# A change to a kernel

A Trainium2 kernel in Tile. Each change is traced through the code before it is run; then its result is given, and at the end why.

## The inputs

From the reference program:

~~~python
D_MODEL = 1024
BATCH = 1
SEQ = 256
DEPTH = 2
EPS = 1e-6
GM_WIDTH = 512
GM_GROUPS = 4
GM_GROUP_DIM = GM_WIDTH // GM_GROUPS
GM_CHUNK = 128
SSM_INNER = 1024
SSM_HEAD_DIM = 64
SSM_HEADS = SSM_INNER // SSM_HEAD_DIM
SSM_GROUPS = 2
SSM_STATE = 128
SSM_CONV = 4
SSM_CONV_DIM = SSM_INNER + 2 * SSM_GROUPS * SSM_STATE
SSM_CHUNK = 128
DA_HEADS = 4
DA_HEAD_DIM = 64
DA_V_DIM = 2 * DA_HEAD_DIM
DA_QK_WIDTH = DA_HEADS * 2 * DA_HEAD_DIM
DA_WIDTH = DA_HEADS * DA_V_DIM
ROPE_DIM = DA_HEAD_DIM // 4
ROPE_THETA = 500000.0
Q_BLOCK = 128
N_BRANCH = 3
IN_SIZES = (GM_WIDTH, GM_WIDTH, SSM_INNER, SSM_CONV_DIM, SSM_HEADS, DA_QK_WIDTH, DA_QK_WIDTH, DA_WIDTH, N_BRANCH * D_MODEL)
IN_DIM = sum(IN_SIZES)
FFN_DIM = 2816
FFN_CONV = 3
kernel_name = 'hybrid_gmlp_ssd_diffattn_block'
_drawn_inputs = setup_inputs
def setup_inputs(seed: int = 0) -> dict:
    key = jax.random.key(seed)
    ks = jax.random.split(key, 32)
    f32 = jnp.float32
    L = DEPTH
    def nrm(k, shape, scale):
        return jax.random.normal(k, shape, f32) * scale
    def gain(k, shape):
        return 1.0 + 0.05 * jax.random.normal(k, shape, f32)
    dt_init = jnp.exp(jax.random.uniform(ks[9], (L, SSM_HEADS), f32, math.log(1e-3), math.log(1e-1)))
    return {
        'x': nrm(ks[0], (BATCH, SEQ, D_MODEL), 1.0),
        'attn_norm_g': gain(ks[1], (L, D_MODEL)),
        'w_in': nrm(ks[2], (L, D_MODEL, IN_DIM), D_MODEL ** -0.5),
        'gm_v_norm_g': gain(ks[3], (L, GM_WIDTH)),
        'gm_w_s': nrm(ks[4], (L, GM_GROUPS, GM_CHUNK, GM_CHUNK), GM_CHUNK ** -0.5),
        'gm_b_s': 1.0 + 0.1 * jax.random.normal(ks[5], (L, GM_GROUPS, GM_CHUNK), f32),
        'ssm_conv_w': nrm(ks[6], (L, SSM_CONV_DIM, SSM_CONV), SSM_CONV ** -0.5),
        'ssm_conv_b': nrm(ks[7], (L, SSM_CONV_DIM), 0.02),
        'ssm_dt_bias': dt_init + jnp.log(-jnp.expm1(-dt_init)),
        'ssm_a_log': jnp.log(jax.random.uniform(ks[10], (L, SSM_HEADS), f32, 1.0, 16.0)),
        'ssm_d': gain(ks[11], (L, SSM_HEADS)),
        'ssm_norm_g': gain(ks[12], (L, SSM_INNER)),
        'da_q_norm_g': gain(ks[13], (L, DA_HEAD_DIM)),
        'da_k_norm_g': gain(ks[14], (L, DA_HEAD_DIM)),
        'da_lambda': nrm(ks[15], (L, 4, DA_HEAD_DIM), 0.1),
        'da_subln_g': gain(ks[16], (L, DA_V_DIM)),
        'w_branch_a': nrm(ks[17], (L, GM_WIDTH, D_MODEL), GM_WIDTH ** -0.5),
        'w_branch_b': nrm(ks[18], (L, SSM_INNER, D_MODEL), SSM_INNER ** -0.5),
        'w_branch_c': nrm(ks[19], (L, DA_WIDTH, D_MODEL), DA_WIDTH ** -0.5),
        'w_out': nrm(ks[20], (L, D_MODEL, D_MODEL), D_MODEL ** -0.5),
        'ffn_norm_g': gain(ks[21], (L, D_MODEL)),
        'ffn_w_up': nrm(ks[22], (L, D_MODEL, 2 * FFN_DIM), D_MODEL ** -0.5),
        'ffn_conv_w': nrm(ks[23], (L, 2 * FFN_DIM, FFN_CONV), FFN_CONV ** -0.5),
        'ffn_conv_b': nrm(ks[24], (L, 2 * FFN_DIM), 0.02),
        'ffn_w_down': nrm(ks[25], (L, FFN_DIM, D_MODEL), FFN_DIM ** -0.5),
    }
def setup_inputs(seed=0):
    import zlib
    import numpy as np
    out = dict(_drawn_inputs(seed))
    spreads = {}
    factors = {'gm_v_norm_g': 4.051,
     'ssm_conv_b': 3.29,
     'da_q_norm_g': 2.686,
     'da_lambda': 6.266,
     'ffn_conv_b': 3.185,
     'ssm_d': 2.742,
     'da_subln_g': 2.711}
    for name, (base, spread) in spreads.items():
        noise = np.random.default_rng([zlib.crc32(name.encode()), seed]).standard_normal(out[name].shape)
        drawn = base * np.exp(spread * noise) if base else spread * noise
        out[name] = jnp.asarray(drawn.astype(out[name].dtype))
    for name, factor in factors.items():
        out[name] = (out[name] * factor).astype(out[name].dtype)
    return out
~~~

## The kernel

This version passes the check below. Parts that the changes do not touch are left out, as marked.

~~~python
import math
from contextlib import ExitStack
import numpy as np
import concourse.bass as bass
import concourse.tile as tile
from concourse import mybir
from concourse._compat import with_exitstack
F32 = mybir.dt.float32
F32R = mybir.dt.float32r
BF16 = mybir.dt.bfloat16
AF = mybir.ActivationFunctionType
ALU = mybir.AluOpType
AX = mybir.AxisListType
PSUM = bass.MemoryType.PSUM
DRAM = bass.MemoryType.DRAM
P = 128
D = 1024
S = 256
L = 2
EPS = 1e-6
FFN = 2816
NFT = FFN // P
HEADS = 16
BLK = 2048
HB = 1024
NS4, NS2, NWB = 18, 7, 5
C_U, C_V, C_Z, C_XBC, C_DT, C_Q, C_K, C_DV, C_G = 0, 512, 1024, 2048, 3584, 3600, 4112, 4624, 5136
R_GMG, R_GMB, R_SSG, R_DTB, R_D, R_QK, R_SUB = 0, 512, 1024, 2048, 2064, 2080, 2208
R_N = 2336
PC_CW, PC_CB, PC_FW, PC_FB = 0, 48, 60, 60 + 6 * NFT
PC_N = PC_FB + 2 * NFT
G_N = 16
K_ID, K_TRI, K_NEG, K_CC, K_SS = 0, 128, 256, 384, 416
K_N = 448
def feat_block(w, c0, c1):
    a = w.reshape(8, P, -1)
    return np.stack([a[:, :, c : c + P].transpose(1, 0, 2) for c in (c0, c1)], 1).reshape(P, BLK)
def tok_blocks(w):
    k, n = w.shape
    a = w.reshape(k // 512, 4, P, n // 512, 512).transpose(3, 0, 2, 1, 4)
    return list(a.reshape(-1, P, BLK))
def out_blocks(w):
    a = w.reshape(2, 4, P, 2, 4, P).transpose(0, 3, 2, 4, 1, 5)
    return list(a.reshape(-1, P, BLK))
def down_blocks(w):
    return list(w.reshape(NFT // 2, 2, P, D).transpose(0, 2, 1, 3).reshape(-1, P, BLK))
def layer_stream(w_in, wa, wb, wc, w_out, w_up, w_down):
    out = []
    for c in (C_Q, C_K, C_DV):
        out += tok_blocks(w_in[:, c : c + 512])
    for j in range(6):
        out.append(feat_block(w_in, C_XBC + 256 * j, C_XBC + 256 * j + P))
    out += tok_blocks(w_in[:, C_Z : C_Z + 1024])
    out += tok_blocks(w_in[:, C_V : C_V + 512])
    for j in range(2):
        out.append(feat_block(w_in, C_U + 256 * j, C_U + 256 * j + P))
    for i, wx in ((0, wa), (2, wc), (1, wb)):
        for n in range(2):
            out += tok_blocks(w_in[:, C_G + 1024 * i + 512 * n : C_G + 1024 * i + 512 * (n + 1)])
            out += tok_blocks(wx[:, 512 * n : 512 * (n + 1)])
    out += out_blocks(w_out)
    up = [feat_block(w_up, P * j, FFN + P * j) for j in range(NFT)]
    down = down_blocks(w_down)
    for kind, j in ffn_order():
        out.append((up if kind == "up" else down)[j])
    return out
def ffn_order():
    order = []
    done = 0
    for j in range(NFT):
        order.append(("up", j))
        if j >= 3 and j % 2 == 1:
            order.append(("down", done))
            done += 1
    while done < NFT // 2:
        order.append(("down", done))
        done += 1
    return order
def bc(ap, n):
    return ap.unsqueeze(len(ap.shape)).to_broadcast([*ap.shape, n])
@with_exitstack
def block_kernel(ctx: ExitStack, tc: tile.TileContext, x, wstream, wdt, rows, prol, pcols, gains, gmw, consts, out):
    nc = tc.nc
    cpool = ctx.enter_context(tc.tile_pool(name="cpool", bufs=1))
    lpool = ctx.enter_context(tc.tile_pool(name="lpool", bufs=1))
    wpool = ctx.enter_context(tc.tile_pool(name="wpool", bufs=3))
    big = ctx.enter_context(tc.tile_pool(name="big", bufs=1))
    sm = ctx.enter_context(tc.tile_pool(name="sm", bufs=2))
    pspool = ctx.enter_context(tc.tile_pool(name="pspool", bufs=8, space=PSUM))
    dpool = ctx.enter_context(tc.tile_pool(name="dpool", bufs=2, space=DRAM))
    def ps(name):
        return pspool.tile([P, 512], F32, tag="ps", name=name)
    def s4(name, shape, dt=F32):
        return big.tile(shape, dt, tag="s4", name=name, bufs=NS4)
    def s2(name, shape, dt=F32):
        return sm.tile(shape, dt, tag="s2", name=name, bufs=NS2)
    x_sb = cpool.tile([P, 8, S], F32, name="x_sb")
    gcol = cpool.tile([P, L * G_N], F32, name="gcol")
    nc.scalar.dma_start(gcol, gains)
    for k in range(4):
        nc.scalar.dma_start(x_sb[:, 2 * k : 2 * k + 2, :], x[:, 2 * k : 2 * k + 2, :])
    cst = cpool.tile([P, K_N], F32, name="cst")
    nc.gpsimd.dma_start(cst, consts)
    ident = cst[:, K_ID : K_ID + P]
    tri = cst[:, K_TRI : K_TRI + P]
    cc = cst[:, K_CC : K_CC + 32].rearrange("p (i d) -> p i d", i=2)
    ssn = cst[:, K_SS : K_SS + 32].rearrange("p (i d) -> p i d", i=2)
    mhalf = cpool.tile([P, 32], F32, name="mhalf")
    nc.gpsimd.memset(mhalf, -0.5)
    ones = cpool.tile([P, 1], F32, name="ones")
    nc.gpsimd.memset(ones, 1.0)
    identb = cpool.tile([P, P], BF16, name="identb")
    negb = cpool.tile([P, P], BF16, name="negb")
    pr = cpool.tile([P, L, 272], F32, name="pr")
    lprod = cpool.tile([P, 2 * L, 64], F32, name="lprod")
    lsum = cpool.tile([P, L, 2], F32, name="lsum")
    lexp = cpool.tile([P, L, 2], F32, name="lexp")
    aneg = cpool.tile([P, L, HEADS], F32, name="aneg")
    neglam = cpool.tile([P, L], F32, name="neglam")
    def prologue():
        nc.vector.tensor_copy(identb, ident)
        nc.vector.tensor_copy(negb, cst[:, K_NEG : K_NEG + P])
        nc.gpsimd.dma_start(pr, prol.rearrange("(o l) f -> o l f", o=1).to_broadcast([P, L, 272]))
        for l in range(L):
            lv = pr[:, l, 0:256].rearrange("p (a b d) -> p a b d", a=2, b=2)
            nc.vector.tensor_tensor(lprod[:, 2 * l : 2 * l + 2, :], lv[:, :, 0, :], lv[:, :, 1, :], op=ALU.mult)
        nc.vector.tensor_reduce(lsum.rearrange("p l a -> p (l a)"), lprod, op=ALU.add, axis=AX.X)
        nc.scalar.activation(lexp, lsum, AF.Exp)
        nc.scalar.activation(aneg, pr[:, :, 256:272], AF.Exp)
        nc.vector.tensor_scalar(aneg, aneg, -1.0, None, op0=ALU.mult)
        nc.vector.tensor_tensor(neglam, lexp[:, :, 1], lexp[:, :, 0], op=ALU.subtract)
        for l in range(L):
            lam_init = 0.8 - 0.6 * math.exp(-0.3 * l)
            nc.vector.tensor_scalar(neglam[:, l : l + 1], neglam[:, l : l + 1], -lam_init, None, op0=ALU.add)
    stream = {"i": 0, "raw": None, "half": 0}
    def next_half():
        i, hf = stream["i"], stream["half"]
        if hf == 0:
            raw = wpool.tile([P, BLK], F32, tag="raw", name=f"raw{i}", bufs=3)
            if i == 0:
                for q in range(2):
                    nc.sync.dma_start(raw[:, q * HB : (q + 1) * HB], wstream[i, :, q * HB : (q + 1) * HB])
            else:
                nc.sync.dma_start(raw, wstream[i])
            stream["raw"] = raw
        src = stream["raw"][:, hf * HB : (hf + 1) * HB]
        hi = wpool.tile([P, HB], F32R, tag="whi", name=f"whi{i}_{hf}", bufs=NWB)
        lo = wpool.tile([P, HB], F32R, tag="wlo", name=f"wlo{i}_{hf}", bufs=NWB)
        nc.scalar.activation(hi, src, AF.Copy)
        nc.vector.tensor_tensor(lo, src, hi.bitcast(F32), op=ALU.subtract)
        if hf == 1:
            stream["i"] += 1
        stream["half"] = 1 - hf
        return hi, lo
    side = []
    def add_side(gen, rate):
        side.append([gen, rate, 0.0])
        return side[-1]
    def tick():
        for e in list(side):
            e[2] += e[1]
            while e[2] >= 1 and e in side:
                e[2] -= 1
                step(e)
    def step(e):
        try:
            next(e[0])
        except StopIteration:
            side.remove(e)
    def finish(e):
        while e in side:
            step(e)
    def mm3(o, a_hi, a_lo, b_hi, b_lo, start, stop):
        nc.tensor.matmul(o, a_hi, b_hi, start=start, stop=False)
        nc.tensor.matmul(o, a_hi, b_lo, start=False, stop=False)
        nc.tensor.matmul(o, a_lo, b_hi, start=False, stop=stop)
    def feat_half(o, h_hi, h_lo):
        whi, wlo = next_half()
        for k in range(8):
            ks = slice(k * P, (k + 1) * P)
            mm3(o, whi[:, ks], wlo[:, ks], h_hi[:, k, :], h_lo[:, k, :], k == 0, k == 7)
        tick()
    def tok_group(name, act, nk, evac, between=None):
        outs = [ps(f"{name}_{i}") for i in range(2)]
        for q in range(nk // 2):
            whi, wlo = next_half()
            for i in range(2):
                for kk in range(2):
                    k = 2 * q + kk
                    cs = slice(kk * 512, (kk + 1) * 512)
                    mm3(outs[i], *act(k, i), whi[:, cs], wlo[:, cs], k == 0, k == nk - 1)
                if k == nk - 1:
                    evac(i, outs[i])
            if between and q == 0:
                between()
            tick()
    def rsqrt_mean(src, n, scale, name):
        r = sm.tile([P, 32], F32, tag="rstd", name=name, bufs=4)
        nc.gpsimd.tensor_scalar(r[:, :n], src, scale, EPS, op0=ALU.mult, op1=ALU.add)
        r2 = sm.tile([P, 32], F32, tag="rstd2", name=name + "p", bufs=6)
        nc.gpsimd.tensor_tensor(r2[:, :n], r[:, :n], mhalf[:, :n], op=ALU.pow)
        return r2
    def split_T(dst_hi, dst_lo, src, scale=1.0):
        nc.scalar.activation(dst_hi, src, AF.Copy, scale=scale)
        if scale == 1.0:
            nc.vector.tensor_tensor(dst_lo, src, dst_hi.bitcast(F32), op=ALU.subtract)
        else:
            nc.vector.scalar_tensor_tensor(
                dst_lo, src, scale, dst_hi.bitcast(F32), op0=ALU.mult, op1=ALU.subtract
            )
    def transpose_split(src, dst, name, nk, scale=1.0):
        for b in range(nk // 4):
            t = ps(f"{name}_t{b}")
            for j in range(4):
                k = 4 * b + j
                nc.tensor.transpose(t[:, j * P : (j + 1) * P], src[:, k * P : (k + 1) * P], ident)
            split_T(*dst(4 * b, 4 * b + 4), t.rearrange("p (k t) -> p k t", k=4), scale)
    def into(hi, lo, i):
        ts = slice(i * P, (i + 1) * P)
        return lambda k0, k1: (hi[:, k0:k1, ts], lo[:, k0:k1, ts])
    def of(hi, lo):
        return lambda k, i: (hi[:, k, i * P : (i + 1) * P], lo[:, k, i * P : (i + 1) * P])
    def scaled_tile(k, g, h_hi, h_lo):
        gk = gcol[:, g + k : g + k + 1]
        nc.scalar.activation(h_hi[:, k, :], x_sb[:, k, :], AF.Identity, scale=gk)
        nc.vector.scalar_tensor_tensor(
            h_lo[:, k, :], x_sb[:, k, :], gk, h_hi[:, k, :].bitcast(F32), op0=ALU.mult, op1=ALU.subtract
        )
    def add_pair(b, o):
        xv = x_sb[:, 2 * b : 2 * b + 2, :]
        nc.vector.tensor_tensor(xv, o.rearrange("p (m t) -> p m t", m=2), xv, op=ALU.add)
    def norm_factors(name):
        t = ps(f"{name}_ss")
        for b in range(4):
            sq = s2(f"{name}_sq{b}", [P, 2, S])
            nc.scalar.activation(sq, x_sb[:, 2 * b : 2 * b + 2, :], AF.Square)
            for i in range(2):
                for kk in range(2):
                    nc.tensor.matmul(
                        t[:, 4 * i + b : 4 * i + b + 1], sq[:, kk, i * P : (i + 1) * P], ones, start=kk == 0, stop=kk == 1
                    )
        ss = sm.tile([P, 2], F32, tag="nss", name=f"{name}_s", bufs=2)
        nc.vector.tensor_reduce(ss, t[:, 0:8].rearrange("p (i b) -> p i b", i=2), op=ALU.add, axis=AX.X)
        r = rsqrt_mean(ss, 2, 1.0 / D, f"{name}_r")
        t2 = ps(f"{name}_rb")
        for i in range(2):
            nc.tensor.matmul(
                t2[:, i * P : (i + 1) * P], r[:, i : i + 1].to_broadcast([P, P]), ident, start=True, stop=True
            )
        row = sm.tile([P, S], F32, tag="rrow", name=f"{name}_row", bufs=1)
        nc.vector.tensor_copy(row, t2[:, 0:S])
        rh = sm.tile([P, 2], F32, tag="rhalf", name=f"{name}_rh", bufs=2)
        nc.vector.tensor_scalar(rh, r[:, 0:2], 0.5, None, op0=ALU.mult)
        return r, rh, row
    def hT_pair(name):
        return (
            big.tile([P, 8, S], F32R, tag="hThi", name=name + "_hi", bufs=1),
            big.tile([P, 8, S], F32R, tag="hTlo", name=name + "_lo", bufs=1),
        )
    hT = hT_pair("h0")
    for k in range(8):
        scaled_tile(k, 0, *hT)
    for l in range(L):
        lam_init = 0.8 - 0.6 * math.exp(-0.3 * l)
        h_hi, h_lo = hT
        h_act = of(h_hi, h_lo)
        nf = {}
        qk = [s4(f"qk{l}_{i}", [P, D]) for i in range(2)]
        va = s4(f"va{l}", [P, 2, 512])
        def evac_qk(c0):
            def f(i, o):
                nc.scalar.activation(qk[i][:, c0 : c0 + 512], o, AF.Identity, scale=nf["r"][:, i : i + 1])
            return f
        def factors():
            nf["r"], nf["rh"], nf["row"] = norm_factors(f"an{l}")
        tok_group(f"q{l}", h_act, 8, evac_qk(0), factors)
        r_in, rh_in, row_in = nf["r"], nf["rh"], nf["row"]
        pc = lpool.tile([P, PC_N], F32, tag="pcols", name=f"pc{l}", bufs=2)
        nc.gpsimd.dma_start(pc, pcols[l])
        rw = lpool.tile([P, R_N], F32, tag="rows", name=f"rows{l}", bufs=1)
        nc.gpsimd.dma_start(rw, rows[l : l + 1, :].to_broadcast([P, R_N]))
        wd = lpool.tile([P, 8, HEADS], F32, tag="wdt", name=f"wdt{l}", bufs=1)
        nc.gpsimd.dma_start(wd, wdt[l])
        gw = lpool.tile([P, 4, P], F32, tag="gmw", name=f"gmw{l}", bufs=1)
        nc.gpsimd.dma_start(gw, gmw[l])
        nc.gpsimd.tensor_tensor(gw, gw, tri.unsqueeze(1).to_broadcast([P, 4, P]), op=ALU.mult)
        if l == 0:
            prologue()
        sub_g = lpool.tile([P, P], F32, tag="subg", name=f"subg{l}", bufs=1)
        nc.vector.tensor_scalar(sub_g, rw[:, R_SUB : R_SUB + P], 1.0 - lam_init, None, op0=ALU.mult)
        wd_hi = lpool.tile([P, 8, HEADS], F32R, tag="wdthi", name=f"wdthi{l}", bufs=1)
        wd_lo = lpool.tile([P, 8, HEADS], F32R, tag="wdtlo", name=f"wdtlo{l}", bufs=1)
        split_T(wd_hi, wd_lo, wd)
        tok_group(f"k{l}", h_act, 8, evac_qk(512))
        tok_group(
            f"va{l}", h_act, 8,
            lambda i, o: nc.scalar.activation(va[:, i, :], o, AF.Identity, scale=r_in[:, i : i + 1]),
        )
        yc_hi = s4(f"ychi{l}", [P, 4, S], F32R)
        yc_lo = s4(f"yclo{l}", [P, 4, S], F32R)
        qkT = []
        def attention_in():
            ssq = sm.tile([P, 32], F32, tag="ssq", name=f"ssq{l}", bufs=1)
            for i in range(2):
                sq = s4(f"sqk{l}_{i}", [P, D])
                nc.scalar.activation(sq, qk[i], AF.Square)
                nc.vector.tensor_reduce(
                    ssq[:, 16 * i : 16 * i + 16], sq.rearrange("p (g d) -> p g d", d=64), op=ALU.add, axis=AX.X
                )
                yield
            r = rsqrt_mean(ssq, 32, 1.0 / 64, f"rqk{l}")
            yield
            qg = rw[:, R_QK : R_QK + P].rearrange("p (a d) -> p a d", a=2)
            for i in range(2):
                v = qk[i].rearrange("p (g d) -> p g d", d=64)
                nc.vector.tensor_tensor(v, v, bc(r[:, 16 * i : 16 * i + 16], 64), op=ALU.mult)
                v4 = qk[i].rearrange("p (a g d) -> p a g d", a=2, d=64)
                nc.vector.tensor_tensor(v4, v4, qg.unsqueeze(2).to_broadcast([P, 2, 8, 64]), op=ALU.mult)
                yield
                ra = sm.tile([P, 16, 16], F32, tag="ropea", name=f"ropea{l}_{i}", bufs=1)
                rb = sm.tile([P, 16, 16], F32, tag="ropeb", name=f"ropeb{l}_{i}", bufs=1)
                nc.vector.tensor_tensor(
                    ra, v[:, :, 0:16], cc[:, i : i + 1, :].to_broadcast([P, 16, 16]), op=ALU.mult
                )
                nc.vector.tensor_tensor(
                    rb[:, :, 0:8], v[:, :, 8:16], ssn[:, i : i + 1, 0:8].to_broadcast([P, 16, 8]), op=ALU.mult
                )
                nc.vector.tensor_tensor(
                    rb[:, :, 8:16], v[:, :, 0:8], ssn[:, i : i + 1, 8:16].to_broadcast([P, 16, 8]), op=ALU.mult
                )
                nc.vector.tensor_tensor(v[:, :, 0:16], ra, rb, op=ALU.add)
                yield
            qT, kT = [s4(f"{nm}{l}", [P, 4, S]) for nm in ("qT", "kT")]
            qkT.extend((qT, kT))
            for b, dst in enumerate((qT, kT)):
                for i in range(2):
                    t = ps(f"qkt{l}_{i}_{b}")
                    for j in range(4):
                        k = 4 * b + j
                        nc.tensor.transpose(t[:, j * P : (j + 1) * P], qk[i][:, k * P : (k + 1) * P], ident)
                    nc.scalar.activation(
                        dst[:, :, i * P : (i + 1) * P], t.rearrange("p (k t) -> p k t", k=4), AF.Copy
                    )
                    yield
        def attention():
# ... lines 346 to 349 left out
            def scores(h):
                sc[h] = []
                for m in range(2):
                    o = ps(f"sc{l}_{h}_{m}")
                    ms = slice(64 * m, 64 * m + 64)
                    for i, (c0, n) in enumerate(spans):
                        nc.tensor.matmul(
                            o[:, c0 : c0 + n], qT[ms, h, i * P : (i + 1) * P], kT[ms, h, 0:n], start=True, stop=False
                        )
                        nc.tensor.matmul(o[:, c0 + n - P : c0 + n], identb, negb, start=False, stop=True)
                    sc[h].append(o)
            def soft(h):
                mx = sm.tile([P, 4], F32, tag="mx", name=f"mx{l}_{h}")
                nmx = sm.tile([P, 4], F32, tag="nmx", name=f"nmx{l}_{h}")
                sums = sm.tile([P, 4], F32, tag="sums", name=f"sums{l}_{h}")
# ... lines 365 to 378 left out
            def combine(h):
                p, sums = pe[h]
                rs = sm.tile([P, 4], F32, tag="rs", name=f"rs{l}_{h}", bufs=4)
                nc.vector.reciprocal(rs, sums)
                cf = sm.tile([P, 2], F32, tag="cf", name=f"cf{l}_{h}")
# ... lines 384 to 393 left out
            def turn(h):
                t = ps(f"wt{l}_{h}")
                for j in range(3):
                    nc.tensor.transpose(t[:, j * P : (j + 1) * P], pe[h][0][0][:, j * P : (j + 1) * P], ident)
                wT[h] = s2(f"wT{l}_{h}", [P, 3, P])
                nc.scalar.activation(wT[h].rearrange("p a b -> p (a b)"), t[:, 0:384], AF.Copy)
            def values(h):
                hs = slice(h * P, (h + 1) * P)
                t = ps(f"po{l}_{h}")
                w = wT[h]
                nc.tensor.matmul(t[:, 0:P], w[:, 0, :], va[:, 0, hs], start=True, stop=True)
                nc.tensor.matmul(t[:, P : 2 * P], w[:, 1, :], va[:, 0, hs], start=True, stop=False)
                nc.tensor.matmul(t[:, P : 2 * P], w[:, 2, :], va[:, 1, hs], start=False, stop=True)
                for i in range(2):
                    nc.vector.tensor_scalar(
                        o_sb[:, i, hs], t[:, i * P : (i + 1) * P], r0[h][:, 2 * i : 2 * i + 1], None, op0=ALU.mult
                    )
# ... lines 411 to 416 left out
            oss = sm.tile([P, 8], F32, tag="oss", name=f"oss{l}", bufs=1)
            for i in range(2):
                osq = s2(f"osq{l}_{i}", [P, 512])
                nc.scalar.activation(osq, o_sb[:, i, :], AF.Square)
                nc.vector.tensor_reduce(
                    oss[:, 4 * i : 4 * i + 4], osq.rearrange("p (h d) -> p h d", h=4), op=ALU.add, axis=AX.X
                )
            r = rsqrt_mean(oss, 8, 1.0 / P, f"ro{l}")
            yield
            for i in range(2):
                ov = o_sb[:, i, :].rearrange("p (h d) -> p h d", h=4)
                nc.vector.tensor_tensor(ov, ov, bc(r[:, 4 * i : 4 * i + 4], P), op=ALU.mult)
                nc.vector.tensor_tensor(ov, ov, sub_g.unsqueeze(1).to_broadcast([P, 4, P]), op=ALU.mult)
            yield
            for i in range(2):
                transpose_split(o_sb[:, i, :], into(yc_hi, yc_lo, i), f"yc{l}_{i}", 4)
                yield
        attn_in = add_side(attention_in(), 1)
        xT = [s4(f"xT{l}_{b}", [P, 4, S]) for b in range(2)]
        bcT = s4(f"bcT{l}", [P, 4, S])
        def conv(u, y, wcol, bcol, taps, pcl):
            nc.scalar.activation(
                y, u, AF.Identity, bias=pcl[:, bcol : bcol + 1], scale=pcl[:, wcol + taps - 1 : wcol + taps]
            )
            for d in range(1, taps):
                w = wcol + taps - 1 - d
                nc.vector.scalar_tensor_tensor(
                    y[:, d:], u[:, : S - d], pcl[:, w : w + 1], y[:, d:], op0=ALU.mult, op1=ALU.add
                )
        def normed(o, row, name):
            u = s2(name, [P, 2, S])
            nc.vector.tensor_tensor(
                u, o.rearrange("p (m t) -> p m t", m=2), row.unsqueeze(1).to_broadcast([P, 2, S]), op=ALU.mult
            )
            return u
        for j in range(6):
            o = ps(f"xbc{l}_{j}")
            for m in range(2):
                feat_half(o[:, m * S : (m + 1) * S], h_hi, h_lo)
            u = normed(o, row_in, f"cu{l}_{j}")
            y = s2(f"cv{l}_{j}", [P, 2, S])
            for m in range(2):
                t = 2 * j + m
                conv(u[:, m, :], y[:, m, :], PC_CW + 4 * t, PC_CB + t, 4, pc)
            dst = (*xT, bcT)[j // 2]
            nc.scalar.activation(dst[:, 2 * (j % 2) : 2 * (j % 2) + 2, :], y, AF.Silu)
        pdt = ps(f"pdt{l}")
        for i in range(2):
            ts = slice(i * P, (i + 1) * P)
            for k in range(8):
                mm3(pdt[:, i * 16 : i * 16 + 16], h_hi[:, k, ts], h_lo[:, k, ts], wd_hi[:, k, :], wd_lo[:, k, :], k == 0, k == 7)
        dtt = sm.tile([P, 2, HEADS], F32, tag="dtt", name=f"dtt{l}", bufs=1)
        dta = sm.tile([P, 2, HEADS], F32, tag="dta", name=f"dta{l}", bufs=1)
        def small(nm):
            return sm.tile([P, 2, HEADS], F32, tag=nm, name=f"{nm}{l}", bufs=1)
# ... lines 472 to 480 left out
        last = sm.tile([P, HEADS], F32, tag="last", name=f"last{l}", bufs=1)
        acum = small("acum")
        def ssd_in():
# ... lines 484 to 496 left out
            btok.append(sm.tile([P, 2, P], F32, tag="btok", name=f"btok{l}", bufs=1))
            nc.scalar.activation(btok[0].rearrange("p g n -> p (g n)"), t[:, 0:S], AF.Copy)
            yield
            for i in range(2):
# ... lines 501 to 504 left out
                m = sm.tile([P, 2, P], F32, tag="cbm", name=f"cbm{l}_{i}", bufs=2)
# ... lines 506 to 510 left out
        def ssd():
# ... lines 512 to 534 left out
            acT = sm.tile([16, S], F32, tag="acT", name=f"acT{l}", bufs=1)
            nc.vector.tensor_copy(acT, pt[0:16, 0:S])
            scratch = dpool.tile([16, S], F32, tag="scr", name=f"scr{l}")
# ... lines 538 to 552 left out
            eac = sm.tile([P, HEADS], F32, tag="eac", name=f"eac{l}", bufs=1)
            nc.scalar.activation(eac, acum[:, 1, :], AF.Exp)
            wend = sm.tile([P, HEADS], F32, tag="wend", name=f"wend{l}", bufs=1)
# ... lines 556 to 588 left out
            for i in range(2):
# ... lines 590 to 609 left out
                acc = sm.tile([P, 1], F32, tag="yacc", name=f"yacc{l}_{i}")
# ... lines 611 to 623 left out
        for n in range(2):
            tok_group(
                f"z{l}_{n}", h_act, 8,
                lambda i, o, n=n: nc.scalar.activation(
                    sz[i][:, 512 * n : 512 * n + 512], o, AF.Silu, scale=r_in[:, i : i + 1]
                ),
            )
        vg = s4(f"vg{l}", [P, 2, 512])
        vacc = sm.tile([P, 2], F32, tag="vacc", name=f"vacc{l}")
        uT = s4(f"uT{l}", [P, 4, S])
        def evac_v(i, o):
            nc.scalar.activation(vg[:, i, :], o, AF.Gelu_apprx_tanh, scale=r_in[:, i : i + 1])
            junk = s2(f"vsq{l}_{i}", [P, 512])
            nc.scalar.activation(junk, vg[:, i, :], AF.Square, accum_out=vacc[:, i : i + 1])
        tok_group(f"gv{l}", h_act, 8, evac_v)
        for j in range(2):
            o = ps(f"u{l}_{j}")
            for m in range(2):
                feat_half(o[:, m * S : (m + 1) * S], h_hi, h_lo)
            u = normed(o, row_in, f"uu{l}_{j}")
            nc.scalar.activation(uT[:, 2 * j : 2 * j + 2, :], u, AF.Gelu_apprx_tanh)
        ya_hi = s4(f"yahi{l}", [P, 4, S], F32R)
        ya_lo = s4(f"yalo{l}", [P, 4, S], F32R)
        def gating():
            r = rsqrt_mean(vacc, 2, 1.0 / 512, f"rv{l}")
            for i in range(2):
                nc.vector.scalar_tensor_tensor(
                    vg[:, i, :], vg[:, i, :], r[:, i : i + 1], rw[:, R_GMG : R_GMG + 512], op0=ALU.mult, op1=ALU.mult
                )
            yield
            for i in range(2):
                t = ps(f"gm{l}_{i}")
                for g in range(4):
                    nc.tensor.matmul(t[:, g * P : (g + 1) * P], vg[:, i, g * P : (g + 1) * P], gw[:, g, :], start=True, stop=True)
                y = s2(f"gmy{l}_{i}", [P, 4, P])
                nc.vector.tensor_tensor(
                    y.rearrange("p g t -> p (g t)"), t, rw[:, R_GMB : R_GMB + 512], op=ALU.add
                )
                ts = slice(i * P, (i + 1) * P)
                nc.vector.tensor_tensor(y, y, uT[:, :, ts], op=ALU.mult)
                split_T(ya_hi[:, :, ts], ya_lo[:, :, ts], y)
                yield
        finish(attn_in)
        finish(ssd_first)
        gate_side = add_side(gating(), 0.5)
        attn = add_side(attention(), 1.6)
        ssd_side = add_side(ssd(), 1.0)
        merged = [s4(f"mg{l}_{i}", [P, D]) for i in range(2)]
        def branch(nm, y_act, nk, first, before, between=None):
            for n in range(2):
                cs = slice(512 * n, 512 * n + 512)
                gt = s4(f"gt{l}_{nm}_{n}", [P, 2, 512])
                tok_group(
                    f"g{l}_{nm}_{n}", h_act, 8,
                    lambda i, o: nc.scalar.activation(gt[:, i, :], o, AF.Tanh, scale=rh_in[:, i : i + 1]),
                )
                def evac(i, o):
                    dst = merged[i][:, cs] if first else gt[:, i, :]
                    nc.vector.scalar_tensor_tensor(dst, gt[:, i, :], 1.0, o, op0=ALU.add, op1=ALU.mult)
                    if not first:
                        nc.vector.tensor_tensor(merged[i][:, cs], merged[i][:, cs], gt[:, i, :], op=ALU.add)
                if n == 0:
                    finish(before)
                tok_group(f"b{l}_{nm}_{n}", y_act, nk, evac, between if n == 1 else None)
        mT = []
        def merged_T(b):
            for i in range(2):
                t = ps(f"mt{l}_{i}_{b}")
                for j in range(4):
                    k = 4 * b + j
                    nc.tensor.transpose(t[:, j * P : (j + 1) * P], merged[i][:, k * P : (k + 1) * P], ident)
                split_T(*into(*mT[b], i)(0, 4), t.rearrange("p (k t) -> p k t", k=4), 0.5)
        def first_merged():
            mT.append([s4(f"m{l}_0{nm}", [P, 4, S], F32R) for nm in ("hi", "lo")])
            merged_T(0)
# ... lines 699 to 724 left out
        def down_tile(k, t, whi, wlo):
            ws = slice(t * P, (t + 1) * P)
            mm3(acc[t // 2][:, (t % 2) * S : (t % 2 + 1) * S], whi[:, ws], wlo[:, ws], *act[k], k + t % 2 == 0, k + t % 2 == NFT)
        for kind, j in ffn_order():
# ... lines 729 to 750 left out
            else:
# ... lines 752 to 754 left out
                for t in range(8):
# ... lines 756 to 760 left out
                    for q in (t - 1, t):
                        if l + 1 < L:
                            scaled_tile(q, (l + 1) * G_N, *hT)
                        else:
                            nc.sync.dma_start(out[q], x_sb[:, q, :])
def shape_constants():
    c = np.zeros((P, K_N), np.float32)
    c[:, K_ID : K_ID + P] = np.eye(P)
    r = np.arange(P)
    c[:, K_TRI : K_TRI + P] = r[:, None] <= r[None, :]
    c[:, K_NEG : K_NEG + P] = np.where(r[None, :] <= r[:, None], 0.0, -3.0e38)
    pos = np.arange(S, dtype=np.float32)
    ex = np.arange(0, 16, 2, dtype=np.float32) / np.float32(16)
    inv = np.float32(1.0) / np.power(np.float32(500000.0), ex, dtype=np.float32)
    ang = (pos[:, None] * inv[None, :]).astype(np.float32).astype(np.float64)
    co = np.cos(ang).astype(np.float32).reshape(2, P, 8).transpose(1, 0, 2)
    si = np.sin(ang).astype(np.float32).reshape(2, P, 8).transpose(1, 0, 2)
# ... lines 778 to 780 left out
def kernel(**inputs):
# ... lines 782 to 784 left out
    def tiles(v, per):
        v = v.reshape(-1, P, per)
        return v.transpose(1, 0, 2).reshape(P, -1)
    def pair(v):
        v = v.reshape(2, NFT, P, -1)
        return v.transpose(2, 1, 0, 3).reshape(P, -1)
# ... lines 791 to 831 left out
    args = [
        nc.dram_tensor(f"in_{n}", v.shape, mybir.dt.from_np(v.dtype), kind="ExternalInput").ap()
        for n, v in arrays.items()
    ]
    args.append(nc.dram_tensor("out_x", (8, P, S), F32, kind="ExternalOutput").ap())
# ... lines 837 to 841 left out
~~~

## The check

Each version is built for the chip and then run in the instruction-level simulator with its race detector on. The run must end, and the outputs must be finite and agree with the reference within bounds. A version can fail by a data race, a semaphore race, a deadlock, NaN or inf, wrong values, a read of memory that it has not written, or a refusal by the build. The simulator fills memory that was never written with NaN and refuses most reads of bytes that still belong to an earlier tile. Tile gives a tile its slot at its first write; tiles of one tag take their slots in the order in which the code first writes them, while other ready work may be reordered; a deadlock over slots is found when the kernel is built.

## Change 1, to the kernel above

~~~diff
--- before.py
+++ after.py
@@ -1,4 +1,5 @@
 import math
+from collections import deque
 from contextlib import ExitStack
 import numpy as np
 import concourse.bass as bass
@@ -23,7 +24,7 @@
 HEADS = 16
 BLK = 2048
 HB = 1024
-NS4, NS2, NWB = 18, 7, 5
+NS4, NS2, NWB, AHEAD = 18, 7, 5, 3
 C_U, C_V, C_Z, C_XBC, C_DT, C_Q, C_K, C_DV, C_G = 0, 512, 1024, 2048, 3584, 3600, 4112, 4624, 5136
 R_GMG, R_GMB, R_SSG, R_DTB, R_D, R_QK, R_SUB = 0, 512, 1024, 2048, 2064, 2080, 2208
 R_N = 2336
@@ -31,7 +32,8 @@
 PC_N = PC_FB + 2 * NFT
 G_N = 16
 K_ID, K_TRI, K_NEG, K_CC, K_SS = 0, 128, 256, 384, 416
-K_N = 448
+K_II = 448
+K_N = 464
 def feat_block(w, c0, c1):
     a = w.reshape(8, P, -1)
     return np.stack([a[:, :, c : c + P].transpose(1, 0, 2) for c in (c0, c1)], 1).reshape(P, BLK)
@@ -46,18 +48,16 @@
     return list(w.reshape(NFT // 2, 2, P, D).transpose(0, 2, 1, 3).reshape(-1, P, BLK))
 def layer_stream(w_in, wa, wb, wc, w_out, w_up, w_down):
     out = []
-    for c in (C_Q, C_K, C_DV):
+    for c in (C_Q, C_K, C_DV, C_V):
         out += tok_blocks(w_in[:, c : c + 512])
+    for j in range(2):
+        out.append(feat_block(w_in, C_U + 256 * j, C_U + 256 * j + P))
     for j in range(6):
         out.append(feat_block(w_in, C_XBC + 256 * j, C_XBC + 256 * j + P))
     out += tok_blocks(w_in[:, C_Z : C_Z + 1024])
-    out += tok_blocks(w_in[:, C_V : C_V + 512])
-    for j in range(2):
-        out.append(feat_block(w_in, C_U + 256 * j, C_U + 256 * j + P))
     for i, wx in ((0, wa), (2, wc), (1, wb)):
-        for n in range(2):
-            out += tok_blocks(w_in[:, C_G + 1024 * i + 512 * n : C_G + 1024 * i + 512 * (n + 1)])
-            out += tok_blocks(wx[:, 512 * n : 512 * (n + 1)])
+        out += tok_blocks(w_in[:, C_G + 1024 * i : C_G + 1024 * (i + 1)])
+        out += tok_blocks(wx)
     out += out_blocks(w_out)
     up = [feat_block(w_up, P * j, FFN + P * j) for j in range(NFT)]
     down = down_blocks(w_down)
@@ -97,10 +97,7 @@
     x_sb = cpool.tile([P, 8, S], F32, name="x_sb")
     gcol = cpool.tile([P, L * G_N], F32, name="gcol")
     nc.scalar.dma_start(gcol, gains)
-    for k in range(4):
-        nc.scalar.dma_start(x_sb[:, 2 * k : 2 * k + 2, :], x[:, 2 * k : 2 * k + 2, :])
     cst = cpool.tile([P, K_N], F32, name="cst")
-    nc.gpsimd.dma_start(cst, consts)
     ident = cst[:, K_ID : K_ID + P]
     tri = cst[:, K_TRI : K_TRI + P]
     cc = cst[:, K_CC : K_CC + 32].rearrange("p (i d) -> p i d", i=2)
@@ -109,6 +106,8 @@
     nc.gpsimd.memset(mhalf, -0.5)
     ones = cpool.tile([P, 1], F32, name="ones")
     nc.gpsimd.memset(ones, 1.0)
+    warm = cpool.tile([P, 1], F32, name="warm")
+    nc.scalar.activation(warm, ones, AF.Gelu_apprx_tanh)
     identb = cpool.tile([P, P], BF16, name="identb")
     negb = cpool.tile([P, P], BF16, name="negb")
     pr = cpool.tile([P, L, 272], F32, name="pr")
@@ -118,9 +117,7 @@
     aneg = cpool.tile([P, L, HEADS], F32, name="aneg")
     neglam = cpool.tile([P, L], F32, name="neglam")
     def prologue():
-        nc.vector.tensor_copy(identb, ident)
-        nc.vector.tensor_copy(negb, cst[:, K_NEG : K_NEG + P])
-        nc.gpsimd.dma_start(pr, prol.rearrange("(o l) f -> o l f", o=1).to_broadcast([P, L, 272]))
+        nc.sync.dma_start(pr, prol.rearrange("(o l) f -> o l f", o=1).to_broadcast([P, L, 272]))
         for l in range(L):
             lv = pr[:, l, 0:256].rearrange("p (a b d) -> p a b d", a=2, b=2)
             nc.vector.tensor_tensor(lprod[:, 2 * l : 2 * l + 2, :], lv[:, :, 0, :], lv[:, :, 1, :], op=ALU.mult)
@@ -132,26 +129,41 @@
         for l in range(L):
             lam_init = 0.8 - 0.6 * math.exp(-0.3 * l)
             nc.vector.tensor_scalar(neglam[:, l : l + 1], neglam[:, l : l + 1], -lam_init, None, op0=ALU.add)
-    stream = {"i": 0, "raw": None, "half": 0}
-    def next_half():
-        i, hf = stream["i"], stream["half"]
+    n_halves = 2 * wstream.shape[0]
+    stream = {"i": 0, "raw": None}
+    ready = deque()
+    def load_half():
+        i, hf = divmod(stream["i"], 2)
+        parts = 1
         if hf == 0:
             raw = wpool.tile([P, BLK], F32, tag="raw", name=f"raw{i}", bufs=3)
             if i == 0:
-                for q in range(2):
-                    nc.sync.dma_start(raw[:, q * HB : (q + 1) * HB], wstream[i, :, q * HB : (q + 1) * HB])
+                for q in range(4):
+                    cs = slice(q * 512, (q + 1) * 512)
+                    nc.sync.dma_start(x_sb[:, 2 * q : 2 * q + 2, :], x[:, 2 * q : 2 * q + 2, :])
+                    nc.sync.dma_start(raw[:, cs], wstream[i, :, cs])
             else:
                 nc.sync.dma_start(raw, wstream[i])
             stream["raw"] = raw
+        if i == 0:
+            parts = 2
         src = stream["raw"][:, hf * HB : (hf + 1) * HB]
         hi = wpool.tile([P, HB], F32R, tag="whi", name=f"whi{i}_{hf}", bufs=NWB)
         lo = wpool.tile([P, HB], F32R, tag="wlo", name=f"wlo{i}_{hf}", bufs=NWB)
-        nc.scalar.activation(hi, src, AF.Copy)
-        nc.vector.tensor_tensor(lo, src, hi.bitcast(F32), op=ALU.subtract)
-        if hf == 1:
-            stream["i"] += 1
-        stream["half"] = 1 - hf
-        return hi, lo
+        for q in range(parts):
+            cs = slice(q * HB // parts, (q + 1) * HB // parts)
+            if i == 0:
+                for k in range(2 * hf + q, 2 * hf + q + 1):
+                    scaled_tile(2 * k, 0, *hT0)
+                    scaled_tile(2 * k + 1, 0, *hT0)
+            nc.scalar.activation(hi[:, cs], src[:, cs], AF.Copy)
+            nc.vector.tensor_tensor(lo[:, cs], src[:, cs], hi[:, cs].bitcast(F32), op=ALU.subtract)
+        stream["i"] += 1
+        ready.append((hi, lo))
+    def next_half():
+        while len(ready) <= AHEAD and stream["i"] < n_halves:
+            load_half()
+        return ready.popleft()
     side = []
     def add_side(gen, rate):
         side.append([gen, rate, 0.0])
@@ -230,17 +242,19 @@
         xv = x_sb[:, 2 * b : 2 * b + 2, :]
         nc.vector.tensor_tensor(xv, o.rearrange("p (m t) -> p m t", m=2), xv, op=ALU.add)
     def norm_factors(name):
-        t = ps(f"{name}_ss")
+        tot = None
         for b in range(4):
             sq = s2(f"{name}_sq{b}", [P, 2, S])
             nc.scalar.activation(sq, x_sb[:, 2 * b : 2 * b + 2, :], AF.Square)
-            for i in range(2):
-                for kk in range(2):
-                    nc.tensor.matmul(
-                        t[:, 4 * i + b : 4 * i + b + 1], sq[:, kk, i * P : (i + 1) * P], ones, start=kk == 0, stop=kk == 1
-                    )
+            if b:
+                nc.vector.tensor_tensor(sq, sq, tot, op=ALU.add)
+            tot = sq
+        t = ps(f"{name}_ss")
+        for i in range(2):
+            for kk in range(2):
+                nc.tensor.matmul(t[:, i : i + 1], tot[:, kk, i * P : (i + 1) * P], ones, start=kk == 0, stop=kk == 1)
         ss = sm.tile([P, 2], F32, tag="nss", name=f"{name}_s", bufs=2)
-        nc.vector.tensor_reduce(ss, t[:, 0:8].rearrange("p (i b) -> p i b", i=2), op=ALU.add, axis=AX.X)
+        nc.vector.tensor_copy(ss, t[:, 0:2])
         r = rsqrt_mean(ss, 2, 1.0 / D, f"{name}_r")
         t2 = ps(f"{name}_rb")
         for i in range(2):
@@ -257,9 +271,7 @@
             big.tile([P, 8, S], F32R, tag="hThi", name=name + "_hi", bufs=1),
             big.tile([P, 8, S], F32R, tag="hTlo", name=name + "_lo", bufs=1),
         )
-    hT = hT_pair("h0")
-    for k in range(8):
-        scaled_tile(k, 0, *hT)
+    hT = hT0 = hT_pair("h0")
     for l in range(L):
         lam_init = 0.8 - 0.6 * math.exp(-0.3 * l)
         h_hi, h_lo = hT
@@ -275,22 +287,19 @@
             nf["r"], nf["rh"], nf["row"] = norm_factors(f"an{l}")
         tok_group(f"q{l}", h_act, 8, evac_qk(0), factors)
         r_in, rh_in, row_in = nf["r"], nf["rh"], nf["row"]
+        if l == 0:
+            nc.sync.dma_start(cst, consts)
+            nc.vector.tensor_copy(identb, ident)
+            nc.vector.tensor_copy(negb, cst[:, K_NEG : K_NEG + P])
         pc = lpool.tile([P, PC_N], F32, tag="pcols", name=f"pc{l}", bufs=2)
-        nc.gpsimd.dma_start(pc, pcols[l])
+        nc.sync.dma_start(pc, pcols[l])
         rw = lpool.tile([P, R_N], F32, tag="rows", name=f"rows{l}", bufs=1)
-        nc.gpsimd.dma_start(rw, rows[l : l + 1, :].to_broadcast([P, R_N]))
-        wd = lpool.tile([P, 8, HEADS], F32, tag="wdt", name=f"wdt{l}", bufs=1)
-        nc.gpsimd.dma_start(wd, wdt[l])
+        nc.sync.dma_start(rw, rows[l : l + 1, :].to_broadcast([P, R_N]))
         gw = lpool.tile([P, 4, P], F32, tag="gmw", name=f"gmw{l}", bufs=1)
-        nc.gpsimd.dma_start(gw, gmw[l])
+        nc.sync.dma_start(gw, gmw[l])
         nc.gpsimd.tensor_tensor(gw, gw, tri.unsqueeze(1).to_broadcast([P, 4, P]), op=ALU.mult)
-        if l == 0:
-            prologue()
         sub_g = lpool.tile([P, P], F32, tag="subg", name=f"subg{l}", bufs=1)
         nc.vector.tensor_scalar(sub_g, rw[:, R_SUB : R_SUB + P], 1.0 - lam_init, None, op0=ALU.mult)
-        wd_hi = lpool.tile([P, 8, HEADS], F32R, tag="wdthi", name=f"wdthi{l}", bufs=1)
-        wd_lo = lpool.tile([P, 8, HEADS], F32R, tag="wdtlo", name=f"wdtlo{l}", bufs=1)
-        split_T(wd_hi, wd_lo, wd)
         tok_group(f"k{l}", h_act, 8, evac_qk(512))
         tok_group(
             f"va{l}", h_act, 8,
@@ -309,7 +318,8 @@
                 )
                 yield
             r = rsqrt_mean(ssq, 32, 1.0 / 64, f"rqk{l}")
-            yield
+            for _ in range(3):
+                yield
             qg = rw[:, R_QK : R_QK + P].rearrange("p (a d) -> p a d", a=2)
             for i in range(2):
                 v = qk[i].rearrange("p (g d) -> p g d", d=64)
@@ -423,6 +433,7 @@
                 )
             r = rsqrt_mean(oss, 8, 1.0 / P, f"ro{l}")
             yield
+            yield
             for i in range(2):
                 ov = o_sb[:, i, :].rearrange("p (h d) -> p h d", h=4)
                 nc.vector.tensor_tensor(ov, ov, bc(r[:, 4 * i : 4 * i + 4], P), op=ALU.mult)
@@ -432,6 +443,48 @@
                 transpose_split(o_sb[:, i, :], into(yc_hi, yc_lo, i), f"yc{l}_{i}", 4)
                 yield
         attn_in = add_side(attention_in(), 1)
+        def normed(o, row, name):
+            u = s2(name, [P, 2, S])
+            nc.vector.tensor_tensor(
+                u, o.rearrange("p (m t) -> p m t", m=2), row.unsqueeze(1).to_broadcast([P, 2, S]), op=ALU.mult
+            )
+            return u
+        vg = s4(f"vg{l}", [P, 2, 512])
+        vacc = sm.tile([P, 2], F32, tag="vacc", name=f"vacc{l}")
+        uT = s4(f"uT{l}", [P, 4, S])
+        def evac_v(i, o):
+            nc.scalar.activation(vg[:, i, :], o, AF.Gelu_apprx_tanh, scale=r_in[:, i : i + 1])
+            junk = s2(f"vsq{l}_{i}", [P, 512])
+            nc.scalar.activation(junk, vg[:, i, :], AF.Square, accum_out=vacc[:, i : i + 1])
+        tok_group(f"gv{l}", h_act, 8, evac_v)
+        for j in range(2):
+            o = ps(f"u{l}_{j}")
+            for m in range(2):
+                feat_half(o[:, m * S : (m + 1) * S], h_hi, h_lo)
+            u = normed(o, row_in, f"uu{l}_{j}")
+            nc.scalar.activation(uT[:, 2 * j : 2 * j + 2, :], u, AF.Gelu_apprx_tanh)
+        ya_hi = s4(f"yahi{l}", [P, 4, S], F32R)
+        ya_lo = s4(f"yalo{l}", [P, 4, S], F32R)
+        def gating():
+            r = rsqrt_mean(vacc, 2, 1.0 / 512, f"rv{l}")
+            for i in range(2):
+                nc.vector.scalar_tensor_tensor(
+                    vg[:, i, :], vg[:, i, :], r[:, i : i + 1], rw[:, R_GMG : R_GMG + 512], op0=ALU.mult, op1=ALU.mult
+                )
+            yield
+            for i in range(2):
+                t = ps(f"gm{l}_{i}")
+                for g in range(4):
+                    nc.tensor.matmul(t[:, g * P : (g + 1) * P], vg[:, i, g * P : (g + 1) * P], gw[:, g, :], start=True, stop=True)
+                y = s2(f"gmy{l}_{i}", [P, 4, P])
+                nc.vector.tensor_tensor(
+                    y.rearrange("p g t -> p (g t)"), t, rw[:, R_GMB : R_GMB + 512], op=ALU.add
+                )
+                ts = slice(i * P, (i + 1) * P)
+                nc.vector.tensor_tensor(y, y, uT[:, :, ts], op=ALU.mult)
+                split_T(ya_hi[:, :, ts], ya_lo[:, :, ts], y)
+                yield
+        gate_side = add_side(gating(), 0.5)
         xT = [s4(f"xT{l}_{b}", [P, 4, S]) for b in range(2)]
         bcT = s4(f"bcT{l}", [P, 4, S])
         def conv(u, y, wcol, bcol, taps, pcl):
@@ -443,12 +496,6 @@
                 nc.vector.scalar_tensor_tensor(
                     y[:, d:], u[:, : S - d], pcl[:, w : w + 1], y[:, d:], op0=ALU.mult, op1=ALU.add
                 )
-        def normed(o, row, name):
-            u = s2(name, [P, 2, S])
-            nc.vector.tensor_tensor(
-                u, o.rearrange("p (m t) -> p m t", m=2), row.unsqueeze(1).to_broadcast([P, 2, S]), op=ALU.mult
-            )
-            return u
         for j in range(6):
             o = ps(f"xbc{l}_{j}")
             for m in range(2):
@@ -460,11 +507,26 @@
                 conv(u[:, m, :], y[:, m, :], PC_CW + 4 * t, PC_CB + t, 4, pc)
             dst = (*xT, bcT)[j // 2]
             nc.scalar.activation(dst[:, 2 * (j % 2) : 2 * (j % 2) + 2, :], y, AF.Silu)
+        wd = s4(f"wd{l}", [P, 8, P])
+        nc.gpsimd.memset(wd, 0.0)
+        nc.sync.dma_start(wd[:, :, 0:HEADS], wdt[l])
+        ws = s4(f"ws{l}", [P, 8, P], F32R)
+        nc.scalar.activation(ws, wd, AF.Copy)
+        nc.vector.tensor_tensor(
+            ws[:, :, HEADS : 2 * HEADS], wd[:, :, 0:HEADS], ws[:, :, 0:HEADS].bitcast(F32), op=ALU.subtract
+        )
+        pd = ps(f"pd{l}")
+        for k in range(8):
+            for m, part in enumerate((h_hi, h_lo)):
+                nc.tensor.matmul(pd[:, 0:S], ws[:, k, :], part[:, k, :], start=k + m == 0, stop=k + m == 8)
+        dT = sm.tile([2 * HEADS, S], F32, tag="acT", name=f"dT{l}", bufs=1)
+        nc.vector.tensor_copy(dT, pd[0 : 2 * HEADS, 0:S])
         pdt = ps(f"pdt{l}")
         for i in range(2):
-            ts = slice(i * P, (i + 1) * P)
-            for k in range(8):
-                mm3(pdt[:, i * 16 : i * 16 + 16], h_hi[:, k, ts], h_lo[:, k, ts], wd_hi[:, k, :], wd_lo[:, k, :], k == 0, k == 7)
+            nc.tensor.matmul(
+                pdt[:, 16 * i : 16 * i + 16], dT[:, i * P : (i + 1) * P], cst[0 : 2 * HEADS, K_II : K_II + HEADS],
+                start=True, stop=True,
+            )
         dtt = sm.tile([P, 2, HEADS], F32, tag="dtt", name=f"dtt{l}", bufs=1)
         dta = sm.tile([P, 2, HEADS], F32, tag="dta", name=f"dta{l}", bufs=1)
         def small(nm):
@@ -628,62 +690,31 @@
                     sz[i][:, 512 * n : 512 * n + 512], o, AF.Silu, scale=r_in[:, i : i + 1]
                 ),
             )
-        vg = s4(f"vg{l}", [P, 2, 512])
-        vacc = sm.tile([P, 2], F32, tag="vacc", name=f"vacc{l}")
-        uT = s4(f"uT{l}", [P, 4, S])
-        def evac_v(i, o):
-            nc.scalar.activation(vg[:, i, :], o, AF.Gelu_apprx_tanh, scale=r_in[:, i : i + 1])
-            junk = s2(f"vsq{l}_{i}", [P, 512])
-            nc.scalar.activation(junk, vg[:, i, :], AF.Square, accum_out=vacc[:, i : i + 1])
-        tok_group(f"gv{l}", h_act, 8, evac_v)
-        for j in range(2):
-            o = ps(f"u{l}_{j}")
-            for m in range(2):
-                feat_half(o[:, m * S : (m + 1) * S], h_hi, h_lo)
-            u = normed(o, row_in, f"uu{l}_{j}")
-            nc.scalar.activation(uT[:, 2 * j : 2 * j + 2, :], u, AF.Gelu_apprx_tanh)
-        ya_hi = s4(f"yahi{l}", [P, 4, S], F32R)
-        ya_lo = s4(f"yalo{l}", [P, 4, S], F32R)
-        def gating():
-            r = rsqrt_mean(vacc, 2, 1.0 / 512, f"rv{l}")
-            for i in range(2):
-                nc.vector.scalar_tensor_tensor(
-                    vg[:, i, :], vg[:, i, :], r[:, i : i + 1], rw[:, R_GMG : R_GMG + 512], op0=ALU.mult, op1=ALU.mult
-                )
-            yield
-            for i in range(2):
-                t = ps(f"gm{l}_{i}")
-                for g in range(4):
-                    nc.tensor.matmul(t[:, g * P : (g + 1) * P], vg[:, i, g * P : (g + 1) * P], gw[:, g, :], start=True, stop=True)
-                y = s2(f"gmy{l}_{i}", [P, 4, P])
-                nc.vector.tensor_tensor(
-                    y.rearrange("p g t -> p (g t)"), t, rw[:, R_GMB : R_GMB + 512], op=ALU.add
-                )
-                ts = slice(i * P, (i + 1) * P)
-                nc.vector.tensor_tensor(y, y, uT[:, :, ts], op=ALU.mult)
-                split_T(ya_hi[:, :, ts], ya_lo[:, :, ts], y)
-                yield
+        if l == 0:
+            prologue()
         finish(attn_in)
         finish(ssd_first)
-        gate_side = add_side(gating(), 0.5)
         attn = add_side(attention(), 1.6)
         ssd_side = add_side(ssd(), 1.0)
         merged = [s4(f"mg{l}_{i}", [P, D]) for i in range(2)]
         def branch(nm, y_act, nk, first, before, between=None):
+            gts = []
             for n in range(2):
-                cs = slice(512 * n, 512 * n + 512)
                 gt = s4(f"gt{l}_{nm}_{n}", [P, 2, 512])
+                gts.append(gt)
                 tok_group(
                     f"g{l}_{nm}_{n}", h_act, 8,
                     lambda i, o: nc.scalar.activation(gt[:, i, :], o, AF.Tanh, scale=rh_in[:, i : i + 1]),
                 )
+            finish(before)
+            for n in range(2):
+                cs = slice(512 * n, 512 * n + 512)
                 def evac(i, o):
-                    dst = merged[i][:, cs] if first else gt[:, i, :]
-                    nc.vector.scalar_tensor_tensor(dst, gt[:, i, :], 1.0, o, op0=ALU.add, op1=ALU.mult)
+                    g = gts[n][:, i, :]
+                    dst = merged[i][:, cs] if first else g
+                    nc.vector.scalar_tensor_tensor(dst, g, 1.0, o, op0=ALU.add, op1=ALU.mult)
                     if not first:
-                        nc.vector.tensor_tensor(merged[i][:, cs], merged[i][:, cs], gt[:, i, :], op=ALU.add)
-                if n == 0:
-                    finish(before)
+                        nc.vector.tensor_tensor(merged[i][:, cs], merged[i][:, cs], g, op=ALU.add)
                 tok_group(f"b{l}_{nm}_{n}", y_act, nk, evac, between if n == 1 else None)
         mT = []
         def merged_T(b):
@@ -767,6 +798,7 @@
     c = np.zeros((P, K_N), np.float32)
     c[:, K_ID : K_ID + P] = np.eye(P)
     r = np.arange(P)
+    c[: 2 * HEADS, K_II : K_II + HEADS] = np.concatenate([np.eye(HEADS)] * 2)
     c[:, K_TRI : K_TRI + P] = r[:, None] <= r[None, :]
     c[:, K_NEG : K_NEG + P] = np.where(r[None, :] <= r[:, None], 0.0, -3.0e38)
     pos = np.arange(S, dtype=np.float32)
~~~

### Trace

1. The hunks in order.
 - Imports and constants: `deque`, `AHEAD` = 3, `K_II` = 448, `K_N` = 464.
 - `layer_stream`: V and U move before XBC, and each branch is stored as both gate halves and then both branch halves.
 - Start of the kernel: the x loads and `nc.gpsimd.dma_start(cst, consts)` are removed, and a `warm` activation is added.
 - `prologue`: the bf16 copies are removed, and `pr` is loaded on sync.
 - Weight stream: `load_half`, `ready`, `next_half`; tags raw, whi, wlo; `hT0` is scaled inside.
 - `norm_factors`: the squares are summed on VectorE, then four matmuls go into `t[:, 0:2]`.
 - `hT`: the initial scaling loop is removed.
 - Layer start: `cst` is loaded after the q group with `identb` and `negb`; the other loads move to sync; the `wdt` tiles are removed.
 - Side generators: extra yields. The v/u/gating block moves ahead of the XBC loop.
 - dt projection: `wd` and `ws` in tag s4, `pd`, `dT` in tag acT, and a fold matmul with `K_II`.
 - `prologue()` moves after the z groups; `branch` keeps two gate tiles; `shape_constants` fills `K_II`.

2. Does the stream order match its consumers? The code now consumes q, k, va, gv (two blocks each), two u blocks, six xbc blocks, then z. The host writes `(C_Q, C_K, C_DV, C_V)`, two U blocks, six XBC blocks, then Z. For a branch, `tok_blocks(w_in[:, C_G + 1024 * i : ...])` transposes with the 512-column index outermost, so n = 0 comes first and n = 1 next, as the two gate groups read them. `tok_blocks(wx)` has the same order for the two b groups. The order agrees.

3. Does the lookahead fit in five slots? The first `next_half` loads halves 0, 1, 2, 3 (lengths 0 to 3 pass `<= AHEAD`) and pops half 0. The second call loads half 4 and pops half 1. The third loads half 5 into half 0's slot, after the matmuls on half 0 have already been written in the code. A middle call n loads n+3, whose slot belonged to n-2, consumed likewise. At the end `stream["i"] < n_halves` stops loading and the deque drains. Raw blocks in three slots are read by their two splits before the slot returns. No slot cycle appears here.

4. Are x and hT written before the q matmuls? Half 0 with q = 0 scales k tiles 0, 1, with q = 1 tiles 2, 3; half 1 scales 4, 5 and 6, 7. Block 0's load issues all four `x_sb` DMAs before any of these. `hT0` is bound before the layer loop makes its first call. With `parts` = 2, `cs` is 0:512 and 512:1024, covering `hi` and `lo`. All eight tiles are written in the first call, ahead of the first `mm3`.

5. Is the new square sum correct? For b = 0, `tot` is the first sq. For b = 1, 2, 3, sq is itself plus `tot`, so only two s2 tiles are live. The matmuls for i = 0 open column 0 with kk = 0 and close it with kk = 1, then column 1 does the same. The second `start` clears bits in the bank but not data, by the Trainium skill's PSUM page, and column 0's sum is already closed. `tensor_copy(ss, t[:, 0:2])` reads both written columns, so the sum of squares stands.

6. Who writes `cst` before its first read? `ident` is `cst[:, K_ID : K_ID + P]`. The only printed early write was the gpsimd load, now removed. The new write is

 `if l == 0: nc.sync.dma_start(cst, consts)`

 and it stands after `tok_group(f"q{l}", h_act, 8, evac_qk(0), factors)`. Inside `tok_group`, `if between and q == 0: between()` runs after the first weight half, which calls `factors()` and so `norm_factors("an0")`. That function still issues

 `nc.tensor.matmul(t2[:, i * P : (i + 1) * P], r[:, i : i + 1].to_broadcast([P, P]), ident, start=True, stop=True)`

 for i = 0 and 1. The code order at layer 0 is therefore: q half 0, read of `ident` twice, q halves 1 to 3, then the first write of `cst`.

7. Could dependency tracking turn that order round? Tile records a read-after-write on writes already traced. At the matmul no write of `cst` has been traced, so the matmul has no producer to wait for. The later DMA sees an earlier read and must come after it as write-after-read. No other printed line writes `cst`: `warm`, `ones` and `mhalf` are separate tiles, and every line between the start of the kernel and this matmul is printed. The 128x128 operand is thus never-written SBUF on every schedule. Its NaN fill would pass through `t2` into `row` and on to `normed`, so the unwritten operand is the first fault and non-finite values would be its consequence.

8. The dt projection, briefly. `memset(wd, 0.0)` covers [P, 8, 128]; the DMA fills columns 0:16; `ws` is fully written by the Copy, then columns 16:32 take the low part. The `start` condition k+m == 0 is true once, and k+m == 8 only for k = 7, m = 1. `dT` has 32 rows, and `cst[0:32, 448:464]` stacks two identities, adding high and low parts. At layer 0 this read of `cst` comes after the late load.

9. Tag s4 at the dt projection: qk 2, va, yc 2, qT and kT, vg, uT, ya 2, xT 2, bcT, wd, ws make 16 of 18 even with qk still held. Later tiles depend on lines left out of `ssd_in` and `ssd`, so that total stays open. In `branch`, `evac` reads `n` while its own `tok_group` runs, so `gts[n]` is the right tile. The moved `prologue()` still precedes `add_side(attention())` and `ssd()`; whether the left-out lines of `ssd_in` or the dt block read `aneg` earlier cannot be told.

10. Weighing. The stream order, the lookahead, the x scaling and the dt fold hold. The read of `ident` by layer 0's `norm_factors` ahead of the only load of `cst` is certain, independent of timing, and met within the first projection. An `aneg` read before `prologue()` or an s4 shortage is only possible and rests on unseen lines. The forecast is a refusal for reading memory that was never written, with NaN as the alternative way to report the same fault.

Verdict before the run: it reads memory that it has not written, or goes out of bounds (chance of passing: 3 in 100).

### Result

The version read memory that it had not written, or went out of bounds.

~~~text
RuntimeError: Attempt to read data for sbuf tensor cst_78 (id: 8) accessed memory that's uninitialized
~~~

## Trying a fix

Steps 6 and 7 found this fault: `cst_78` is the tile `cst`, read through `ident` by `norm_factors("an0")` before its only load. The repair needs that load earlier; placing it after block 0's DMAs in `load_half` keeps x and weights first on sync.

~~~diff
--- before.py
+++ after.py
@@ -143,4 +143,5 @@
                     nc.sync.dma_start(x_sb[:, 2 * q : 2 * q + 2, :], x[:, 2 * q : 2 * q + 2, :])
                     nc.sync.dma_start(raw[:, cs], wstream[i, :, cs])
+                nc.sync.dma_start(cst, consts)
             else:
                 nc.sync.dma_start(raw, wstream[i])
@@ -289,5 +290,4 @@
         r_in, rh_in, row_in = nf["r"], nf["rh"], nf["row"]
         if l == 0:
-            nc.sync.dma_start(cst, consts)
             nc.vector.tensor_copy(identb, ident)
             nc.vector.tensor_copy(negb, cst[:, K_NEG : K_NEG + P])
~~~

The first `next_half` now issues the `cst` load before `between()` calls `factors()`, so both `ident` matmuls wait for a traced write. It runs once, and no tile or slot count changes. The failing version already reached the simulator, so a slot deadlock is unlikely. The remaining risk is a hidden second fault: left-out lines may read `aneg` before the moved `prologue()`. Grouping Exp work after Z makes a later reader likelier. Chance of passing: 76 in 100.

The patched version passed the check.

The patched version passed, so the `cst` load now has a place ahead of its readers; it was not run on a chip. The patch cures the fault without extra data waits beyond that dependency. It gives up only the late placement: on sync, `cst` is now issued before weight block 1. The forecast's remark on `aneg` and grouped Exp work was a guess at left-out lines.

## Why change 1 failed

The rule that decides the case comes from the code and the message: Tile by itself makes a read wait only for a write traced before it, and the simulator refuses an ordinary matmul's read of bytes that were never written. Before the change, `nc.gpsimd.dma_start(cst, consts)` at the top of the kernel protected these reads. A chip would be harmed too: `t2` would be built from leftover SBUF bytes in place of the identity, and `row` feeds `normed` for the u and xbc projections (not run).

The trace in hindsight. The forecast was right, and by the real cause: steps 6 and 7 decided it. Steps 2 and 3 hold when recounted: two blocks each for q, k, va and gv, and half n+3 loaded into the slot of n-2. Step 9's 16 s4 tiles is too high as a count of slots held: the two yc tiles are first written at the end of `attention()`, which is added after the z groups, so at most 14 of the tiles it lists are held at the dt projection. Its doubts over `aneg` and s4 rested on left-out lines. The patched version leaves that code unchanged, so its pass settles both for the check.

To carry over. When a change moves the load of a shared constant tile, find the first reader of every slice alias of it, including reads inside callbacks run partway through an earlier group, and check that the new load is written in the code before that reader.
